# A change to a kernel

A Trainium2 kernel in Tile. Each change is traced through the code before it is run; then its result is given, and at the end why.

## The inputs

From the reference program:

~~~python
D_MODEL = 1024
BATCH = 1
SEQ = 1024
DEPTH = 1
CHUNK = 64
LEFT_CHUNKS = 8
BAND = (LEFT_CHUNKS + 1) * CHUNK
Q_BLOCK = 128
EPS = 1e-6
NEG = -1e30
A_HEADS = 8
A_HEAD_DIM = 64
A_WIDTH = A_HEADS * A_HEAD_DIM
REL_CLIP = 128
B_HEADS = 4
B_HEAD_DIM = 64
B_V_DIM = 2 * B_HEAD_DIM
B_QK_WIDTH = B_HEADS * 2 * B_HEAD_DIM
B_WIDTH = B_HEADS * B_V_DIM
T5_BUCKETS = 32
T5_MAX_DIST = 128
N_BRANCH = 2
D_FF = 2816
MIX_IN = 3 * A_WIDTH + 2 * B_QK_WIDTH + B_WIDTH + N_BRANCH * D_MODEL
SPLITS = list(np.cumsum([A_WIDTH, A_WIDTH, A_WIDTH, B_QK_WIDTH, B_QK_WIDTH, B_WIDTH]).tolist())
kernel_name = "hybrid_chunk_band_diff_attn_gated_macaron"
_drawn_inputs = setup_inputs
def setup_inputs(seed: int = 0) -> dict:
    key = jax.random.key(seed)
    ks = jax.random.split(key, 24)
    def dense(k, shape, fan_in):
        return jax.random.normal(k, shape, jnp.float32) * (fan_in ** -0.5)
    def gain(k, shape):
        return 1.0 + 0.05 * jax.random.normal(k, shape, jnp.float32)
    L = DEPTH
    return {
        "x": jax.random.normal(ks[0], (BATCH, SEQ, D_MODEL), jnp.float32),
        "ffn1_norm": gain(ks[1], (L, D_MODEL)),
        "ffn1_w_in": dense(ks[2], (L, D_MODEL, 2 * D_FF), D_MODEL),
        "ffn1_w_out": dense(ks[3], (L, D_FF, D_MODEL), D_FF),
        "mix_norm": gain(ks[4], (L, D_MODEL)),
        "w_mix_in": dense(ks[5], (L, D_MODEL, MIX_IN), D_MODEL),
        "b_gate": 0.02 * jax.random.normal(ks[6], (L, N_BRANCH * D_MODEL), jnp.float32),
        "rel_bias_a": 0.1 * jax.random.normal(ks[7], (L, A_HEADS, 2 * REL_CLIP + 1), jnp.float32),
        "lambda_q1": 0.1 * jax.random.normal(ks[8], (L, B_HEAD_DIM), jnp.float32),
        "lambda_k1": 0.1 * jax.random.normal(ks[9], (L, B_HEAD_DIM), jnp.float32),
        "lambda_q2": 0.1 * jax.random.normal(ks[10], (L, B_HEAD_DIM), jnp.float32),
        "lambda_k2": 0.1 * jax.random.normal(ks[11], (L, B_HEAD_DIM), jnp.float32),
        "subln_g": gain(ks[12], (L, B_V_DIM)),
        "t5_bias": 0.1 * jax.random.normal(ks[13], (B_HEADS, T5_BUCKETS), jnp.float32),
        "w_branch_a": dense(ks[14], (L, A_WIDTH, D_MODEL), A_WIDTH),
        "w_branch_b": dense(ks[15], (L, B_WIDTH, D_MODEL), B_WIDTH),
        "w_o": dense(ks[16], (L, D_MODEL, D_MODEL), D_MODEL),
        "ffn2_norm": gain(ks[17], (L, D_MODEL)),
        "ffn2_w_in": dense(ks[18], (L, D_MODEL, 2 * D_FF), D_MODEL),
        "ffn2_w_out": dense(ks[19], (L, D_FF, D_MODEL), D_FF),
        "final_norm": gain(ks[20], (D_MODEL,)),
    }
def setup_inputs(seed=0):
    import zlib
    import numpy as np
    out = dict(_drawn_inputs(seed))
    spreads = {}
    factors = {'b_gate': 8.0,
     'rel_bias_a': 8.0,
     'lambda_k1': 8.0,
     'lambda_q2': 8.0,
     'subln_g': 3.158,
     't5_bias': 2.675,
     'ffn2_norm': 3.146}
    for name, (base, spread) in spreads.items():
        noise = np.random.default_rng([zlib.crc32(name.encode()), seed]).standard_normal(out[name].shape)
        drawn = base * np.exp(spread * noise) if base else spread * noise
        out[name] = __import__('jax').numpy.asarray(drawn.astype(out[name].dtype))
    for name, factor in factors.items():
        out[name] = (out[name] * factor).astype(out[name].dtype)
    return out
~~~

## The kernel

This version passes the check below. Parts that the changes do not touch are left out, as marked.

~~~python
import math
from contextlib import ExitStack
import concourse.bass as bass
import concourse.tile as tile
from concourse import mybir
from concourse.masks import make_identity
from concourse._compat import with_exitstack
F32 = mybir.dt.float32
F32R = mybir.dt.float32r
AF = mybir.ActivationFunctionType
ALU = mybir.AluOpType
PSUM = bass.MemoryType.PSUM
DRAM = bass.MemoryType.DRAM
P = 128
S = 1024
D = 1024
NT = S // P
KT = D // P
HALF = 512
FF = 2816
NF = FF // P
NK = NF // 2
# ... lines 23 to 25 left out
EPS = 1e-6
BIG = 1e30
LAMBDA_INIT = 0.8 - 0.6 * math.exp(0.0)
QA, KA, VA, QB, KB, VB, GATE = 0, 512, 1024, 1536, 2048, 2560, 3072
T5_RUNS = [
    (-1023, -91, 15), (-90, -64, 14), (-63, -46, 13), (-45, -32, 12),
    (-31, -23, 11), (-22, -16, 10), (-15, -12, 9), (-11, -8, 8),
    (-7, -7, 7), (-6, -6, 6), (-5, -5, 5), (-4, -4, 4), (-3, -3, 3),
    (-2, -2, 2), (-1, -1, 1), (0, 0, 0), (1, 1, 17), (2, 2, 18), (3, 3, 19),
    (4, 4, 20), (5, 5, 21), (6, 6, 22), (7, 7, 23), (8, 11, 24),
# ... lines 36 to 42 stand in the diff
EB = 1152
@with_exitstack
def hybrid_layer_kernel(ctx, tc, x, ffn1_norm, ffn1_w_in, ffn1_w_out, mix_norm, w_mix_in,
                        b_gate, rel_bias_a, lambda_q1, lambda_k1, lambda_q2, lambda_k2,
                        subln_g, t5_bias, w_branch_a, w_branch_b, w_o, ffn2_norm,
                        ffn2_w_in, ffn2_w_out, final_norm, out):
    nc = tc.nc
    x, out = x[0], out[0]
    w_mix = w_mix_in[0]
    const = ctx.enter_context(tc.tile_pool(name="const", bufs=1))
    small = ctx.enter_context(tc.tile_pool(name="small", bufs=4))
    sb = ctx.enter_context(tc.tile_pool(name="sb", bufs=1))
    dram = ctx.enter_context(tc.tile_pool(name="dram", bufs=1, space=DRAM))
    def big(shape, name, dtype=F32R):
        return sb.tile(shape, dtype, tag="big", bufs=14, name=name)
    def raw_tile(shape, name="raw", dtype=F32):
        return sb.tile(shape, dtype, tag="raw", bufs=RAW, name=name)
    def unit(shape, name="unit"):
        return sb.tile(shape, F32R, tag="w", bufs=WU, name=name)
    def temp(shape, name="temp"):
        return sb.tile(shape, F32, tag="f", bufs=TF, name=name)
    def wtemp(shape, name, dtype=F32):
        return sb.tile(shape, dtype, tag="t", bufs=TT, name=name)
    def branch_unit(shape, name):
        return wtemp(shape, name, F32R)
    ident = const.tile([P, P], F32, name="ident")
    make_identity(nc, ident)
    junk = const.tile([P, HALF], mybir.dt.bfloat16, name="junk")
    neg_half = const.tile([P, 1], F32, name="neg_half")
    nc.vector.memset(neg_half, -0.5)
    def split(src, hi, lo, scale=None, on_pool=False):
        if scale is None:
            nc.scalar.copy(out=hi, in_=src)
        else:
            nc.scalar.activation(out=hi, in_=src, func=AF.Copy, scale=scale)
        h = hi.bitcast(F32)
        if scale is None:
            (nc.gpsimd if on_pool else nc.vector).tensor_tensor(out=lo, in0=src, in1=h, op=ALU.subtract)
        else:
            nc.vector.scalar_tensor_tensor(out=lo, in0=src, scalar=scale, in1=h,
                                           op0=ALU.mult, op1=ALU.subtract)
    def split_units(src, make=unit, on_pool=False):
        hi, lo = (make(list(src.shape), n) for n in ("whi", "wlo"))
        split(src, hi, lo, on_pool=on_pool)
        return hi, lo
    def add(out_, a, b, op=ALU.add):
        nc.vector.tensor_tensor(out=out_, in0=a, in1=b, op=op)
    def w_cols(w, c0, n, k0=0, nk=KT):
        return w.rearrange("(k p) f -> p k f", p=P)[:, k0:k0 + nk, c0:c0 + n]
    def load(src, tile_):
        nc.sync.dma_start(out=tile_, in_=src)
        return tile_
    def move(eng, dst, src):
        eng.dma_start(out=dst.bitcast(F32), in_=src.bitcast(F32))
    def mm3(ps, a, b, first, last, shared=False):
        nc.tensor.matmul(ps, a[0], b[0], start=first, stop=False, skip_group_check=shared)
        nc.tensor.matmul(ps, a[0], b[1], start=False, stop=False, skip_group_check=shared)
        nc.tensor.matmul(ps, a[1], b[0], start=False, stop=last, skip_group_check=shared)
    def load_gain(g, eng=nc.gpsimd):
# ... lines 102 to 109 stand in the diff
        return [xt[:, :HALF], xt[:, HALF:]]
    def store_rows(dst, xt):
        for d in range(2):
            nc.sync.dma_start(out=dst[:, d * HALF:(d + 1) * HALF], in_=xt[d])
    def rstd_row(xt):
        ssq = small.tile([P, 2], F32, tag="ssq", name="ssq")
        for d in range(2):
            nc.scalar.activation(out=junk, in_=xt[d], func=AF.Square,
                                 scale=D ** -0.5, accum_out=ssq[:, d:d + 1])
        v = small.tile([P, 1], F32, tag="v", name="v")
        nc.vector.scalar_tensor_tensor(out=v, in0=ssq[:, 0:1], scalar=EPS, in1=ssq[:, 1:2],
                                       op0=ALU.add, op1=ALU.add)
        return rsqrt(v)
# ... lines 123 to 168 stand in the diff
            add(t[name], a, b, ALU.subtract)
            return t[name]
        def get(name):
            if name == "T1":
                diff("T1", blocks["B12"], blocks["B11"])
            elif name == "T2":
                diff("T2", blocks["B22"], t["T1"])
            elif name == "T3":
# ... lines 177 to 183 stand in the diff
            self.ps, self.shape, self.sink, self.held, self.chains = ps, shape, sink, {}, {}
        def acc(self, m):
            name = PRODUCTS[m][2]
            first = name not in self.chains
            if first:
                n = math.prod(self.shape[1:])
                full = self.ps.tile([P, HALF], F32, tag="mm", bufs=6, name="prod")[:, :n]
                self.chains[name] = (full if len(self.shape) == 2 else
                                     full.rearrange("p (a b) -> p a b", a=self.shape[1]))
            return self.chains[name], first
        def after(self, m, p):
            def hold(name):
                self.held[name] = temp(self.shape, name)
                nc.scalar.copy(out=self.held[name], in_=p)
            def give(name, th, blk):
                h = self.held[name]
                add(h, p, h)
                self.sink(th, blk, h)
            if m in (0, 1, 3):
                hold(("c11", "c22", None, "c12")[m])
            elif m == 2:
                give("c11", 0, 0)
            elif m < 6:
# ... lines 207 to 242 stand in the diff
    def ffn_in(w_in, u, ps, extra=None):
        silu, hid = [], {}
        def put(name, i, src):
            nc.sync.dma_start(out=h_ops[name][i], in_=src)
        def hidden(j, th):
            i, odd = j // 2, j % 2
            if (th, odd) != (1, 0):
                put(("A11", "A22" if th else "A12")[odd], i, hid[j, th])
            if not (odd and th):
                return
            a11, a21, a12, a22 = (hid.pop(k) for k in ((j - 1, 0), (j - 1, 1), (j, 0), (j, 1)))
            s1, s2 = temp([P, HALF], "hs1"), temp([P, HALF], "hs2")
            add(s1, a21, a22)
            put("S1", i, s1)
            add(a21, a11, a21, ALU.subtract)
            put("S3", i, a21)
            add(s2, s1, a11, ALU.subtract)
# ... lines 260 to 301 stand in the diff
            for j0 in range(i0, i1, n):
                r = min(n, i1 - j0)
                b = raw_tile([P, 2, HALF], name) if n == 2 else big([P, 4, HALF], name, F32)
                nc.sync.dma_start(out=b[:, :r], in_=wv[int(name[1]) - 1][
                    :, j0:j0 + r, (int(name[2]) - 1) * HALF:int(name[2]) * HALF])
# ... lines 307 to 375 stand in the diff
    x_mix = drams(NT, [P, D], "xx")
    q_d = drams(8, [2, P, S], "q", F32R)
    k_d = drams(8, [2, P, S], "k", F32R)
    v_d = drams(2, [S, 2 * HALF], "v", F32R)
    g_d = drams(2 * KT, [P, S], "g")
    ta_d = drams(KT, [P, S], "ta")
    diag_a = dram.tile([A_HEADS, P, EA], F32, name="diag_a")
    diag_b = dram.tile([B_HEADS, P, EB], F32, name="diag_b")
    rows = lambda a: [a[t * P:(t + 1) * P, :] for t in range(NT)]
    gsub = const.tile([P, 1], F32, name="gsub")
    bg = const.tile([P, 16], F32, name="bg")
    neg_lam = const.tile([P, 1], F32, name="neg_lam")
    lams = []
    def setup(ps):
        def stage(shape, name):
            return sb.tile(shape, F32, tag="gain", bufs=1, name=name)
# ... lines 392 to 407 left out
        trb = ps.tile([P, 4, P], F32, tag="tr", bufs=2, name="trb")
# ... lines 409 to 412 left out
        def write_rows(diag, heads, length, src, e0, e1):
            r = P // heads
            for c in range(heads):
                nc.gpsimd.dma_start(out=diag[:, c * r:(c + 1) * r, e0:e1], in_=src)
# ... lines 417 to 422 left out
        tb = small.tile([P, 32], F32, tag="tb", bufs=1, name="tb")
        nc.gpsimd.dma_start(out=tb, in_=spread(t5_bias, B_HEADS, 32))
        for e0, e1 in ((0, EB - HALF), (EB - HALF, EB)):
            eb = stage([P, EB - HALF], "eb")
            for lo, hi, b in T5_RUNS:
                i0, i1 = max(lo + 1023, e0), min(hi + 1024, e1)
                if i0 < i1:
# ... lines 430 to 446 stand in the diff
            rw = [load(w_cols(w_mix, c0, HALF, 2 * r, 2), raw_tile([P, 2, HALF])) for r in range(4)]
            gets = [weight_ops({"B11": rw[q][:, :, :256], "B12": rw[q][:, :, 256:],
                                "B21": rw[2 + q][:, :, :256], "B22": rw[2 + q][:, :, 256:]},
                               [P, 2, 256]) for q in range(2)]
            def make_sink(a):
                def sink(th, blk, ap):
                    for s in range(2):
                        o = sb.tile([P, HALF], F32R, tag="f", bufs=TF, name="vo")
                        if br == 0:
                            hi = bass.AP(o.tensor, o.offset, [o.ap[0], [256, 2], [192, 2], [1, 64]])
                            lo = bass.AP(o.tensor, o[:, 64:65].offset, [o.ap[0], [256, 2], [64, 2], [1, 64]])
                            src = ap[:, s, :].rearrange("p (a b d) -> p a b d", a=2, b=2)
                        else:
                            hi, lo = (o.rearrange("p (h c d) -> p h c d", h=2, c=2)[:, :, c, :] for c in range(2))
                            src = ap[:, s, :].rearrange("p (h d) -> p h d", h=2)
                        split(src, hi, lo)
                        t = 4 * th + 2 * a + s
                        move(nc.sync, v_d[br][t * P:(t + 1) * P, blk * HALF:(blk + 1) * HALF], o)
                return sink
            ch = [Combine(ps, [P, 2, 256], make_sink(a)) for a in range(2)]
            for ms in ((0, 1), (2, 3), (4, 5), (6,)):
                ops = {}
                for a in range(2):
                    for m in ms:
                        an, bn, _ = PRODUCTS[m]
                        if a == 0:
                            ops[m] = [g(bn) for g in gets]
                        acc, first = ch[a].acc(m)
                        for s in range(2):
                            c = slice((2 * a + s) * P, (2 * a + s + 1) * P)
                            for k in range(4):
                                mm3(acc[:, s, :], [v[:, k, c] for v in u2[an]],
                                    [v[:, k % 2, :] for v in ops[m][k // 2]],
# ... lines 480 to 525 stand in the diff
    with tc.tile_pool(name="ps2", bufs=1, space=PSUM) as ps:
        e1, e2 = (small.tile([P, 1], F32, tag="le", bufs=2, name="le") for _ in range(2))
        nc.scalar.activation(out=e1, in_=lams[0], func=AF.Exp)
        nc.scalar.activation(out=e2, in_=lams[1], func=AF.Exp)
        nc.vector.tensor_tensor(out=e2, in0=e2, in1=e1, op=ALU.subtract)
        nc.vector.tensor_scalar(out=neg_lam, in0=e2, scalar1=-LAMBDA_INIT, scalar2=None, op0=ALU.add)
        def load_qkv(n):
            qs, ks, kl = (big([P, 2, S], name) for name in ("qs", "ks", "kl"))
            for c in range(2):
                half = slice(64 * c, 64 * c + 64)
                move(nc.sync, qs[half], q_d[n][c].rearrange("(h p) s -> p h s", p=64))
                for v, kt in enumerate((ks, kl)):
                    move(nc.sync, kt[half], k_d[n][v].rearrange("(h p) s -> p h s", p=64))
            vt = big([P, NT, 256], "vt")
# ... lines 540 to 634 left out
                wr = load(w_cols(w_branch_a[0], jj * 256, 256, 0, 4), sb.tile([P, 4, 256], F32, tag="gain", bufs=1, name="wa"))
# ... lines 636 to 646 left out
        def jobs_b(hb, filler):
            ctx_ = {}
            def job(i):
# ... lines 650 to 701 left out
                dg = small.tile([P, P], F32, tag="dg", bufs=3, name="dg")
                nc.gpsimd.tensor_tensor(out=dg, in0=ident, in1=rsqrt(v).to_broadcast([P, P]), op=ALU.mult)
                yield
                tr = ps.tile([P, 4, P], F32, tag="pt", bufs=2, name="try")
                nc.tensor.matmul(tr[:, 0, :], o1, dg, start=True, stop=True)
                c = slice(i * P, (i + 1) * P)
                split(tr[:, 0, :], y[:, 0, c], y[:, 1, c], scale=gsub)
            return [job(i) for i in range(NT)]
        jobs, nbs = [], []
        for pr in range(4):
            jobs += jobs_a(pr)
        filler = branch_a()
        due = [0]
        for hb in range(4):
            jobs += jobs_b(hb, filler)
        run(jobs)
# ... lines 718 to 770 stand in the diff
            o = raw_tile([P, D], "o")
            r = rstd_row(xt)
            for d in range(2):
                c = slice(d * HALF, (d + 1) * HALF)
                nc.vector.scalar_tensor_tensor(out=o[:, c], in0=xt[d], scalar=r, in1=gain_f[:, c],
                                               op0=ALU.mult, op1=ALU.mult)
                nc.sync.dma_start(out=out[t * P:(t + 1) * P, c], in_=o[:, c])
        def early2():
            for t in range(4):
                finish2(t, halves(load(x_part[t], raw_tile([P, D], "xt"))))
# ... lines 781 to 787 stand in the diff
_OUTS = [((1, S, D), 'float32')]
def kernel(**inputs):
    import numpy as _np
    import concourse.bacc as _bacc
    import concourse.tile as _tile
    from concourse import mybir as _mybir
    from concourse.bass_utils import run_bass_kernel_spmd as _run
    nc = _bacc.Bacc("TRN2", target_bir_lowering=False, num_devices=1)
    arrays, args = {}, []
    for name in _INS:
        a = _np.ascontiguousarray(inputs[name])
        arrays[f"in_{name}_dram"] = a
        args.append(nc.dram_tensor(f"in_{name}_dram", a.shape, _mybir.dt.from_np(a.dtype), kind="ExternalInput").ap())
    for i, (shape, dtype) in enumerate(_OUTS):
# ... lines 802 to 808 left out
~~~

## The check

Each version is built for the chip and then run in the instruction-level simulator with its race detector on. The run must end, and the outputs must be finite and agree with the reference within bounds. A version can fail by a data race, a semaphore race, a deadlock, NaN or inf, wrong values, a read of memory that it has not written, or a refusal by the build. The simulator fills memory that was never written with NaN and refuses most reads of bytes that still belong to an earlier tile. Tile gives a tile its slot at its first write; tiles of one tag take their slots in the order in which the code first writes them, while other ready work may be reordered; a deadlock over slots is found when the kernel is built.

## Change 1, to the kernel above

~~~diff
--- before.py
+++ after.py
@@ -36,7 +36,6 @@
     (12, 15, 25), (16, 22, 26), (23, 31, 27), (32, 45, 28), (46, 128, 29),
 ]
 RAW, WU, TF, TT = 6, 18, 10, 3
-SPARE = ("T3", "N4", "B22")
 WA = 640
 EA = 768
 WB = 1024
@@ -102,8 +101,8 @@
         t = sb.tile([P, D], F32, tag="gain", bufs=1, name="gain")
         eng.dma_start(out=t, in_=g.partition_broadcast(P))
         return t
-    def rsqrt(v):
-        r = small.tile([P, 1], F32, tag="r", name="r")
+    def rsqrt(v, tag="r", bufs=4):
+        r = small.tile([P, 1], F32, tag=tag, bufs=bufs, name="r")
         nc.gpsimd.tensor_tensor(out=r, in0=v, in1=neg_half, op=ALU.pow)
         return r
     def halves(xt):
@@ -123,46 +122,54 @@
     PRODUCTS = (("A11", "B11", "q"), ("S1", "T1", "r"), ("A12", "B21", "s"), ("S2", "T2", "q"),
                 ("S4", "B22", "r"), ("S3", "T3", "q"), ("A22", "N4", "q"))
     U_OPS = ("A11", "A12", "S1", "S2", "S3", "S4", "A22")
-    def new_u():
-        return {n: tuple(big([P, 4, HALF], f"{n}{c}") for c in "hl") for n in U_OPS}
-    def norm_pair(pr, xt, gain, u, ps, on_vector=False):
-        diag = []
-        for h in range(2):
-            r = rstd_row(xt[h])
-            dg = small.tile([P, P], F32, tag="dg", bufs=3, name="dg")
-            nc.vector.tensor_scalar(out=dg, in0=ident, scalar1=r, scalar2=None, op0=ALU.mult)
-            diag.append(dg)
-            for d in range(2):
-                c = slice(d * HALF, (d + 1) * HALF)
-                (nc.vector if on_vector else nc.gpsimd).tensor_tensor(
-                    out=xt[h][d], in0=xt[h][d], in1=gain[:, c], op=ALU.mult)
-        c = slice(pr * P, (pr + 1) * P)
-        def block(h, d):
+    def new_u(names):
+        return {n: tuple(big([P, 4, HALF], f"{n}{c}") for c in "hl") for n in names}
+    class Row:
+        def __init__(self, x):
+            self.x = x
+            self.ssq = small.tile([P, 2], F32, tag="rsq", bufs=10, name="rsq")
+        def take(self, d, gain, eng=nc.gpsimd):
+            nc.scalar.activation(out=junk, in_=self.x[d], func=AF.Square, scale=D ** -0.5,
+                                 accum_out=self.ssq[:, d:d + 1])
+            eng.tensor_tensor(out=self.x[d], in0=self.x[d], in1=gain[:, d * HALF:(d + 1) * HALF], op=ALU.mult)
+        def factor(self):
+            v = small.tile([P, 1], F32, tag="v", name="v")
+            nc.vector.scalar_tensor_tensor(out=v, in0=self.ssq[:, 0:1], scalar=EPS, in1=self.ssq[:, 1:2],
+                                           op0=ALU.add, op1=ALU.add)
+            self.r = rsqrt(v, "rr", 10)
+        def diag(self):
+            self.dg = small.tile([P, P], F32, tag="dg", bufs=3, name="dg")
+            nc.vector.tensor_scalar(out=self.dg, in0=ident, scalar1=self.r, scalar2=None, op0=ALU.mult)
+        def block(self, d, ps):
             tr = ps.tile([P, 4, P], F32, tag="tr", bufs=2, name="tr")
             for k in range(4):
-                nc.tensor.matmul(tr[:, k, :], xt[h][d][:, k * P:(k + 1) * P], diag[h],
-                                 start=True, stop=True)
+                nc.tensor.matmul(tr[:, k, :], self.x[d][:, k * P:(k + 1) * P], self.dg, start=True, stop=True)
             return tr
-        def put(name, src, on_pool=False):
-            hi, lo = u[name]
-            split(src, hi[:, :, c], lo[:, :, c], on_pool=on_pool)
+    def put(u, name, t, src, on_pool=False):
+        hi, lo = (v[:, :, t * P:(t + 1) * P] for v in u[name])
+        split(src, hi, lo, on_pool=on_pool)
+    def norm0(t, row0, u, ps):
+        row0.diag()
+        for d, name in enumerate(("A11", "A12")):
+            put(u, name, t, row0.block(d, ps))
+    def norm1(t, row0, row1, u, ps):
+        row1.diag()
+        row0.diag()
         a21 = temp([P, 4, P], "a21")
-        nc.scalar.copy(out=a21, in_=block(1, 0))
-        a22 = block(1, 1)
+        nc.scalar.copy(out=a21, in_=row1.block(0, ps))
+        a22 = row1.block(1, ps)
         s1 = temp([P, 4, P], "s1")
         add(s1, a22, a21)
-        put("A22", a22)
-        a11 = block(0, 0)
-        put("A11", a11)
+        put(u, "A22", t, a22)
+        a11 = row0.block(0, ps)
         s2, s3, s4 = (temp([P, 4, P], f"s{n}") for n in (2, 3, 4))
         add(s2, s1, a11, ALU.subtract)
         add(s3, a11, a21, ALU.subtract)
-        a12 = block(0, 1)
-        put("A12", a12)
+        a12 = row0.block(1, ps)
         add(s4, a12, s2, ALU.subtract)
-        for n, s in (("S1", s1), ("S2", s2), ("S4", s4), ("S3", s3)):
-            put(n, s, n in ("S4", "S3"))
-    def weight_ops(blocks, shape, on_pool=()):
+        for n, v in (("S1", s1), ("S2", s2), ("S4", s4), ("S3", s3)):
+            put(u, n, t, v, n in ("S4", "S3"))
+    def weight_ops(blocks, shape):
         t = {}
         def diff(name, a, b):
             t[name] = wtemp(shape, name)
@@ -177,7 +184,7 @@
                 diff("T3", blocks["B22"], blocks["B12"])
             elif name == "N4":
                 diff("N4", blocks["B21"], t["T2"])
-            return split_units(t[name] if name in t else blocks[name], on_pool=name in on_pool)
+            return split_units(t[name] if name in t else blocks[name])
         return get
     class Combine:
         def __init__(self, ps, shape, sink):
@@ -207,36 +214,40 @@
                 give(*(("c12", 0, 1), ("c22", 1, 1))[m - 4])
             else:
                 self.sink(1, 0, p)
-    def weights(w, c1, c2, on_pool=()):
-        r1, r2 = (load(w_cols(w, c, P), raw_tile([P, KT, P])) for c in (c1, c2))
-        return weight_ops({"B11": r1[:, :4], "B21": r1[:, 4:], "B12": r2[:, :4], "B22": r2[:, 4:]},
-                          [P, 4, P], on_pool)
     later = []
     def flush():
         while later:
             later.pop()()
-    def strassen_t(get, u, ps, make_sink, pieces=1):
-        n = HALF // pieces
-        ops = {}
-        for piece in range(pieces):
-            c = slice(piece * n, (piece + 1) * n)
-            ch = Combine(ps, [P, n], make_sink(piece * n, n))
-            def product(m, c=c, ch=ch):
-                an, bn, _ = PRODUCTS[m]
-                if bn not in ops:
-                    ops[bn] = get(bn)
-                acc, first = ch.acc(m)
-                for k in range(4):
-                    mm3(acc, [v[:, k, :] for v in ops[bn]], [v[:, k, c] for v in u[an]],
-                        first and k == 0, k == 3, not first)
-                ch.after(m, acc)
-            for m in range(len(PRODUCTS) - 1):
-                product(m)
-                if m == 0:
+    class Pair:
+        def __init__(self, w, c1, c2, u, ps, sink):
+            self.w, self.c, self.u = w, (c1, c2), u
+            self.sums = Combine(ps, [P, HALF], sink)
+            self.todo = list(range(len(PRODUCTS)))
+        def product(self, m, get):
+            an, bn, _ = PRODUCTS[m]
+            w = get(bn)
+            acc, first = self.sums.acc(m)
+            for k in range(4):
+                mm3(acc, [v[:, k, :] for v in w], [v[:, k, :] for v in self.u[an]],
+                    first and k == 0, k == 3, not first)
+            self.sums.after(m, acc)
+        def load(self, n):
+            return load(w_cols(self.w, self.c[n], P), raw_tile([P, KT, P]))
+        def head(self):
+            r1 = self.load(0)
+            get = weight_ops({"B11": r1[:, :4], "B21": r1[:, 4:]}, [P, 4, P])
+            for m in (0, 2):
+                self.product(m, get)
+                self.todo.remove(m)
+        def rest(self):
+            r1, r2 = (self.load(n) for n in range(2))
+            get = weight_ops({"B11": r1[:, :4], "B21": r1[:, 4:], "B12": r2[:, :4], "B22": r2[:, 4:]},
+                             [P, 4, P])
+            for n, m in enumerate(self.todo[:-1]):
+                self.product(m, get)
+                if n == 0:
                     flush()
-            later.append(lambda product=product: product(len(PRODUCTS) - 1))
-            if piece < pieces - 1:
-                yield
+            later.append(lambda: self.product(self.todo[-1], get))
     def run_all(gen):
         for _ in gen:
             pass
@@ -260,42 +271,42 @@
             put("S2", i, s2)
             add(a12, a12, s2, ALU.subtract)
             put("S4", i, a12)
-        for j in range(NF):
+        def make_sink(j):
+            keep = {}
+            def sink(th, blk, ap):
+                if blk == 0:
+                    dst = temp([P, HALF], "gate") if th else ap
+                    silu.append(nc.scalar.activation(out=dst, in_=ap, func=AF.Silu))
+                    ap = dst
+                keep[th, blk] = ap
+                if (th, 0) in keep and (th, 1) in keep:
+                    hid[j, th] = h = keep[th, 1]
+                    nc.vector.tensor_tensor(out=h, in0=h, in1=keep[th, 0], op=ALU.mult)
+                    hidden(j, th)
+            return sink
+        pairs = [Pair(w_in, j * P, FF + j * P, u, ps, make_sink(j)) for j in range(NF)]
+        for p in pairs[:3]:
+            p.head()
+            yield
+        for j, p in enumerate(pairs):
             if j == 4 and extra:
                 with tc.issue_after(silu[-1].ins):
                     extra(ps)
-            def make_sink(c0, n, j=j):
-                keep = {}
-                def sink(th, blk, ap):
-                    if blk == 0:
-                        dst = temp([P, n], "gate") if th else ap
-                        silu.append(nc.scalar.activation(out=dst, in_=ap, func=AF.Silu))
-                        ap = dst
-                    keep[th, blk] = ap
-                    if (th, 0) in keep and (th, 1) in keep:
-                        h = keep[th, 1]
-                        if n == HALF:
-                            hid[j, th] = h
-                        elif (j, th) not in hid:
-                            hid[j, th] = temp([P, HALF], "hid")
-                        nc.vector.tensor_tensor(out=h if n == HALF else hid[j, th][:, c0:c0 + n], in0=h,
-                                                in1=keep[th, 0], op=ALU.mult)
-                        if c0 + n == HALF:
-                            hidden(j, th)
-                return sink
-            yield from strassen_t(weights(w_in, j * P, FF + j * P, () if j else SPARE),
-                                  u, ps, make_sink, 1 if j else 2)
-    OUT_PRODUCTS = (("A11", "B11", "q", 0, 0, False), ("S1", "T1", "r", 1, 1, False),
-                    ("S2", "T2", "q", 0, 1, False), ("S4", "B22", "r", 0, 1, True),
-                    ("S3", "T3", "q", 1, 1, True), ("A12", "B21", "s", 0, 0, True),
-                    ("A22", "N4", "q", 1, 0, True))
-    BLOCK_LOADS = {(0, 0): (("B11", 0, 8),), (0, 1): (("B11", 8, 11), ("B12", 0, 4)),
-                   (0, 3): (("B12", 4, 8),), (0, 7): (("B12", 8, 11),),
-                   (1, 0): (("B22", 0, 4),), (1, 4): (("B22", 4, 8),), (1, 8): (("B22", 8, 11),),
-                   (3, 0): (("B21", 0, 4),), (3, 4): (("B21", 4, 8),), (3, 8): (("B21", 8, 11),)}
-    def ffn_out(w_out, x_src, x_dst, ps, early, late):
+            p.rest()
+    OUT = {"P1": ("A11", "B11", "q", 0, 0), "P2": ("A12", "B21", "s", 0, 0), "P3": ("S4", "B22", "r", 0, 1),
+           "P4": ("A22", "N4", "q", 1, 0), "P5": ("S1", "T1", "r", 1, 1), "P6": ("S2", "T2", "q", 0, 1),
+           "P7": ("S3", "T3", "q", 1, 1)}
+    FFN_ORDER = ("P1", "P5", "P6", "P3", "P7", "P2", "P4")
+    WO_ORDER = ("P1", "P2", "P6", "P5", "P3", "P7", "P4")
+    FFN_LOADS = {(0, 0): (("B11", 0, 8),), (0, 1): (("B11", 8, 11), ("B12", 0, 4)),
+                 (0, 3): (("B12", 4, 8),), (0, 7): (("B12", 8, 11),),
+                 (1, 0): (("B22", 0, 4),), (1, 4): (("B22", 4, 8),), (1, 8): (("B22", 8, 11),),
+                 (3, 0): (("B21", 0, 4),), (3, 4): (("B21", 4, 8),), (3, 8): (("B21", 8, 11),)}
+    WO_LOADS = {(0, 0): (("B11", 0, 4), ("B21", 0, 4), ("B12", 0, 4), ("B22", 0, 4))}
+    def out_projection(w_out, operand, order, loads, scale, x_src, x_dst, ps, early, mid, late):
         wv = w_out.rearrange("(i two p) d -> two p i d", two=2, p=P)
-        blocks, banks, begun = {}, {}, set()
+        nk = wv.shape[2]
+        blocks, banks, begun, complete = {}, {}, set(), set()
         rows = [[[None, None] for _ in range(4)] for _ in range(2)]
         def load_block(name, i0, i1):
             n = 2 if name == "B11" else 4
@@ -307,69 +318,95 @@
                 for i in range(r):
                     blocks[name, j0 + i] = b[:, i, :]
         def weight(name, i):
-            if name in ("T1", "T2"):
-                t = blocks["B11", i]
-                add(t, blocks["B12" if name == "T1" else "B22", i], t, ALU.subtract)
+            b11, b12, b21, b22 = (blocks.get((n, i)) for n in ("B11", "B12", "B21", "B22"))
+            if order == WO_ORDER and name == "T2":
+                add(b11, b12, b11, ALU.subtract)
+                t2 = wtemp([P, HALF], "T2")
+                add(t2, b22, b11, ALU.subtract)
+                add(b21, b21, t2, ALU.subtract)
+                return t2
+            if order == FFN_ORDER and name in ("T1", "T2"):
+                add(b11, b12 if name == "T1" else b22, b11, ALU.subtract)
             elif name == "T3":
-                t = blocks["B12", i]
-                add(t, blocks["B22", i], t, ALU.subtract)
-            else:
-                t = blocks["B21" if name == "N4" else name, i]
-            return t
+                add(b12, b22, b12, ALU.subtract)
+            return {"B11": b11, "T1": b11, "T2": b11, "B21": b21, "N4": b21, "B22": b22, "T3": b12}[name]
         def prepare(th, dh):
             for t in range(4):
-                if th == 0:
-                    if t % 2 == 0 and rows[0][t][1 - dh] is None:
-                        xu = big([P, 2, 2, HALF], "x", F32)
-                        for n in range(4):
-                            rows[0][t + n // 2][n % 2] = xu[:, n // 2, n % 2, :]
-                elif dh:
-                    rows[1][t][1] = temp([P, HALF], "xc")
-                elif t % 2 == 0:
-                    xu = raw_tile([P, 2, HALF], "xc")
-                    rows[1][t][0], rows[1][t + 1][0] = xu[:, 0, :], xu[:, 1, :]
-        for m, (an, bn, chain, th, dh, done) in enumerate(OUT_PRODUCTS):
+                if th:
+                    rows[1][t][dh] = sb.tile([P, HALF], F32, tag="w", bufs=WU, name="xc")
+                elif t % 2 == 0 and rows[0][t][1 - dh] is None:
+                    xu = big([P, 2, 2, HALF], "x", F32)
+                    for n in range(4):
+                        rows[0][t + n // 2][n % 2] = xu[:, n // 2, n % 2, :]
+                load(x_src[4 * th + t][:, dh * HALF:(dh + 1) * HALF], rows[th][t][dh])
+        for m, name in enumerate(order):
+            an, bn, chain, th, dh = OUT[name]
             first = chain not in banks
             c = slice(dh * HALF, (dh + 1) * HALF)
             if first:
                 banks[chain] = [ps.tile([P, HALF], F32, tag=tag, bufs=n, name="po") for tag, n in
                                 (("mm", 6), ("mm", 6)) + ((("mm", 6),) * 2 if chain == "q" else (("tr", 2),) * 2)]
-            for i in range(NK):
-                if (m, i) in BLOCK_LOADS:
-                    for args in BLOCK_LOADS[m, i]:
-                        load_block(*args)
-                if m:
-                    ha = temp([P, HALF], "ha")
-                else:
-                    if i % 4 == 0:
-                        h4 = big([P, 4, HALF], "ha", F32)
-                    ha = h4[:, i % 4, :]
-                a = split_units(load(h_ops[an][i], ha))
+            for i in range(nk):
+                for args in loads.get((m, i), ()):
+                    load_block(*args)
+                a = split_units(operand(an, i))
                 w = split_units(weight(bn, i))
-                if bn == "B21":
-                    n4 = blocks["B21", i]
-                    add(n4, n4, blocks["B11", i], ALU.subtract)
+                if order == FFN_ORDER and bn == "B21":
+                    add(blocks[bn, i], blocks[bn, i], blocks["B11", i], ALU.subtract)
                 for t in range(4):
                     mm3(banks[chain][t], [v[:, t * P:(t + 1) * P] for v in a], w,
-                        first and i == 0, i == NK - 1, not first)
+                        first and i == 0, i == nk - 1, not first)
                 if m == 0 and i == 0:
                     flush()
-                if i == 5 and (th, dh) not in begun:
+                if i == (nk - 1) // 2 and (th, dh) not in begun:
                     begun.add((th, dh))
                     prepare(th, dh)
-                    for t in range(4):
-                        load(x_src[4 * th + t][:, c], rows[th][t][dh])
+            done = (th, dh) not in [OUT[o][3:] for o in order[m + 1:]]
             for t in range(4):
                 xt = rows[th][t][dh]
-                nc.vector.scalar_tensor_tensor(out=xt, in0=banks[chain][t], scalar=0.5, in1=xt,
+                nc.vector.scalar_tensor_tensor(out=xt, in0=banks[chain][t], scalar=scale, in1=xt,
                                                op0=ALU.mult, op1=ALU.add)
                 if done and not th:
                     nc.sync.dma_start(out=x_dst[t][:, c], in_=xt)
-            if m == 5:
-                early()
-        late(rows[1])
+            if done:
+                complete.add((th, dh))
+                if th == 0 and (0, 1 - dh) in complete:
+                    early()
+                elif th:
+                    (mid if dh else late)(rows[1])
     def drams(n, shape, name, dtype=F32):
         return [dram.tile(shape, dtype, name=f"{name}{i}") for i in range(n)]
+    def stored(name, i):
+        if name != "A11":
+            return load(h_ops[name][i], temp([P, HALF], "ha"))
+        if i % 4 == 0:
+            stored.tile = big([P, 4, HALF], "ha", F32)
+        return load(h_ops[name][i], stored.tile[:, i % 4, :])
+    def renorm(x_dst, gain, u, ps, projection):
+        row0, row1 = [], []
+        def early():
+            u.update(new_u(("A11", "A12")))
+            for t in range(4):
+                row0.append(Row(halves(load(x_dst[t], raw_tile([P, D], "xt")))))
+            for t in range(4):
+                for d in range(2):
+                    row0[t].take(d, gain)
+                row0[t].factor()
+                norm0(t, row0[t], u, ps)
+        def mid(rows):
+            for t in range(4):
+                row1.append(Row(rows[t]))
+                nc.sync.dma_start(out=x_dst[4 + t][:, HALF:], in_=rows[t][1])
+                row1[t].take(1, gain)
+        def late(rows):
+            u.update(new_u([n for n in U_OPS if n not in u]))
+            for t in range(4):
+                nc.sync.dma_start(out=x_dst[4 + t][:, :HALF], in_=rows[t][0])
+                row1[t].take(0, gain)
+                row1[t].factor()
+                next(projection, None)
+                norm1(t, row0[t], row1[t], u, ps)
+        return early, mid, late
     h_ops = {n: drams(NK, [P, HALF], f"h{n}") for n in U_OPS}
     x_part = drams(NT, [P, D], "xp")
     x_mid = drams(NT, [P, D], "xm")
@@ -430,17 +467,24 @@
                     negate(eb[:, i0 - e0:i1 - e0], tb[:, b:b + 1].to_broadcast([P, i1 - i0]))
             write_rows(diag_b, B_HEADS, EB, eb[:, :e1 - e0], e0, e1)
     with tc.tile_pool(name="ps1", bufs=1, space=PSUM) as ps:
-        u = new_u()
+        u = new_u(U_OPS)
+        gain = load_gain(ffn1_norm[0], nc.scalar)
         ffn1 = ffn_in(ffn1_w_in[0], u, ps, setup)
-        for pr in range(4):
-            xt = [raw_tile([P, D], "xt") for _ in range(2)]
-            for h in range(2):
-                load(rows(x)[pr + 4 * h], xt[h])
-            if pr == 0:
-                gain = load_gain(ffn1_norm[0], nc.scalar)
-            norm_pair(pr, [halves(v) for v in xt], gain, u, ps, pr == 0)
-            if pr == 1:
-                next(ffn1)
+        row0, row1 = [], []
+        for t in range(4):
+            row0.append(Row(halves(load(rows(x)[t], raw_tile([P, D], "xt")))))
+            for d in range(2):
+                row0[t].take(d, gain, nc.gpsimd if t in (1, 2) else nc.vector)
+            row0[t].factor()
+            norm0(t, row0[t], u, ps)
+        for t in range(4):
+            next(ffn1, None)
+            row1.append(Row([sb.tile([P, HALF], F32, tag="w", bufs=WU, name="xt") for _ in range(2)]))
+            for d in range(2):
+                load(rows(x)[4 + t][:, d * HALF:(d + 1) * HALF], row1[t].x[d])
+                row1[t].take(d, gain)
+            row1[t].factor()
+            norm1(t, row0[t], row1[t], u, ps)
         run_all(ffn1)
         u2 = {}
         def project_v(br, c0):
@@ -480,46 +524,39 @@
                                     first and s == 0 and k == 0, k == 3, not (first and s == 0))
                         ch[a].after(m, acc)
         def qk_sink(n):
-            def make_sink(c0, w):
-                def sink(th, blk, ap):
-                    hi = sb.tile([P, w], F32R, tag="f", bufs=TF, name="qkh")
-                    own = (th, blk) != (1, 0)
-                    lo = ap if own else temp([P, w], "qkl")
-                    split(ap, hi, lo, scale=-0.125 if blk == 0 else None)
-                    lo = lo.bitcast(F32R)
-                    for c, v in enumerate((hi, lo)):
-                        move(nc.sync, (k_d if blk else q_d)[n][c, :, th * HALF + c0:th * HALF + c0 + w], v)
-                return sink
-            return make_sink
+            def sink(th, blk, ap):
+                hi = sb.tile([P, HALF], F32R, tag="f", bufs=TF, name="qkh")
+                own = (th, blk) != (1, 0)
+                lo = ap if own else temp([P, HALF], "qkl")
+                split(ap, hi, lo, scale=-0.125 if blk == 0 else None)
+                lo = lo.bitcast(F32R)
+                for c, v in enumerate((hi, lo)):
+                    move(nc.sync, (k_d if blk else q_d)[n][c, :, th * HALF:(th + 1) * HALF], v)
+            return sink
         def gate_sink(j):
-            def make_sink(c0, w):
-                def sink(th, blk, ap):
-                    dst = ap if (th, blk) != (1, 0) else temp([P, w], "sig")
-                    nc.scalar.activation(out=dst, in_=ap, func=AF.Sigmoid, bias=bg[:, KT * blk + j:KT * blk + j + 1])
-                    nc.sync.dma_start(out=g_d[KT * blk + j][:, th * HALF + c0:th * HALF + c0 + w], in_=dst)
-                return sink
-            return make_sink
+            def sink(th, blk, ap):
+                dst = ap if (th, blk) != (1, 0) else temp([P, HALF], "sig")
+                nc.scalar.activation(out=dst, in_=ap, func=AF.Sigmoid, bias=bg[:, KT * blk + j:KT * blk + j + 1])
+                nc.sync.dma_start(out=g_d[KT * blk + j][:, th * HALF:(th + 1) * HALF], in_=dst)
+            return sink
         def mixer_in():
+            pairs = []
             for n in range(8):
                 q0, k0 = (QA, KA) if n < 4 else (QB, KB)
-                yield from strassen_t(weights(w_mix, q0 + (n % 4) * P, k0 + (n % 4) * P, () if n else SPARE),
-                                      u2, ps, qk_sink(n), 1 if n else 2)
+                pairs.append(Pair(w_mix, q0 + (n % 4) * P, k0 + (n % 4) * P, u2, ps, qk_sink(n)))
+            pairs += [Pair(w_mix, GATE + j * P, GATE + D + j * P, u2, ps, gate_sink(j)) for j in range(KT)]
+            for p in pairs[:4]:
+                p.head()
+                yield
+            for n, p in enumerate(pairs):
+                p.rest()
                 if n < 2:
                     flush()
                     project_v(n, (VA, VB)[n])
-            for j in range(KT):
-                yield from strassen_t(weights(w_mix, GATE + j * P, GATE + D + j * P), u2, ps, gate_sink(j))
         gain = load_gain(mix_norm[0])
-        def late1(rows1):
-            for t, xt in enumerate(rows1):
-                store_rows(x_mid[4 + t], xt)
-            u2.update(new_u())
-            for t, xt in enumerate(rows1):
-                norm_pair(t, [halves(load(x_mid[t], raw_tile([P, D], "xt"))), xt], gain, u2, ps)
-                if t == 1:
-                    next(mix)
         mix = mixer_in()
-        ffn_out(ffn1_w_out[0], rows(x), x_mid, ps, lambda: None, late1)
+        out_projection(ffn1_w_out[0], stored, FFN_ORDER, FFN_LOADS, 0.5, rows(x), x_mid, ps,
+                       *renorm(x_mid, gain, u2, ps, mix))
         run_all(mix)
         flush()
     ys = []
@@ -718,53 +755,35 @@
         for _ in filler:
             pass
     with tc.tile_pool(name="ps3", bufs=1, space=PSUM) as ps:
-        def cols(v, g):
-            return v.rearrange("p (h c) -> p h c", h=2)[:, :, g * 256:(g + 1) * 256]
-        m0 = [big([P, 4, HALF], f"m0{c}") for c in "hlhl"]
-        m1 = [big([P, 4, HALF], f"m0{c}") for c in "hlhl"]
-        ms = [[], []]
+        mo = {n: big([P, 4, HALF], f"m{n}", F32) for n in U_OPS}
         for jj in range(KT // 2):
             wr = load(w_cols(w_branch_b[0], jj * 256, 256, 0, 4), raw_tile([P, 4, 256]))
-            for j in (2 * jj, 2 * jj + 1):
-                w = split_units(wr[:, :, (j % 2) * P:(j % 2 + 1) * P], branch_unit)
-                for g in range(2):
-                    gl = load(cols(g_d[KT + j], g), temp([P, 2, 256], "gl"))
-                    ta = load(cols(ta_d[j], g), temp([P, 2, 256], "tA"))
-                    pb = ps.tile([P, HALF], F32, tag="mm", bufs=6, name="pb").rearrange("p (h c) -> p h c", h=2)
+            for odd in range(2):
+                j = 2 * jj + odd
+                w = split_units(wr[:, :, odd * P:(odd + 1) * P], branch_unit)
+                for th in range(2):
+                    c = slice(th * HALF, (th + 1) * HALF)
+                    gl = load(g_d[KT + j][:, c], temp([P, HALF], "gl"))
+                    ta = load(ta_d[j][:, c], temp([P, HALF], "tA"))
+                    pb = ps.tile([P, HALF], F32, tag="mm", bufs=6, name="pb")
                     for k in range(4):
-                        mm3(pb, [v[:, k, :] for v in w], [cols(ys[4 + k][:, v, :], g) for v in range(2)],
-                            k == 0, k == 3)
+                        mm3(pb, [v[:, k, :] for v in w], [ys[4 + k][:, v, c] for v in range(2)], k == 0, k == 3)
                     nc.vector.tensor_tensor(out=gl, in0=pb, in1=gl, op=ALU.mult)
-                    nc.vector.tensor_tensor(out=gl, in0=gl, in1=ta, op=ALU.add)
-                    m = ([m0[2 * (j // 4) + c][:, j % 4, :] for c in range(2)] if g == 0 else
-                         [m1[2 * (j // 4) + c][:, j % 4, :] for c in range(2)])
-                    split(gl.rearrange("p h c -> p (h c)"), *m)
-                    ms[g].append(m)
+                    if (odd, th) == (0, 1):
+                        a21 = ta
+                    else:
+                        m = mo["A12" if odd and not th else "A22" if odd else "A11"][:, jj, :]
+                    add(a21 if (odd, th) == (0, 1) else m, gl, ta)
+            a11, a12, a22, s1, s2, s3, s4 = (mo[n][:, jj, :] for n in ("A11", "A12", "A22", "S1", "S2", "S3", "S4"))
+            add(s1, a21, a22)
+            add(s2, s1, a11, ALU.subtract)
+            nc.gpsimd.tensor_tensor(out=s3, in0=a11, in1=a21, op=ALU.subtract)
+            nc.gpsimd.tensor_tensor(out=s4, in0=a12, in1=s2, op=ALU.subtract)
         gain = load_gain(ffn2_norm[0])
         u3 = {}
         ffn2 = ffn_in(ffn2_w_in[0], u3, ps)
-        for g in range(2):
-            toks = [2 * g + 4, 2 * g, 2 * g + 5, 2 * g + 1]
-            xt = {t: load(x_mid[t], raw_tile([P, D], "xt")) for t in toks}
-            for dh in range(2):
-                c = slice(dh * HALF, (dh + 1) * HALF)
-                for group in ([toks] if (g, dh) != (1, 1) else [toks[:2], toks[2:]]):
-                    po = {t: ps.tile([P, HALF], F32, tag="mm", bufs=6, name="po") for t in group}
-                    for k in range(KT):
-                        w = split_units(load(w_o[0][k * P:(k + 1) * P, c], wtemp([P, HALF], "wr")))
-                        for t in group:
-                            n = 2 * (t // 4) + t % 2
-                            mm3(po[t], [v[:, n * P:(n + 1) * P] for v in ms[g][k]], w, k == 0, k == KT - 1)
-                    for t in group:
-                        nc.vector.tensor_tensor(out=xt[t][:, c], in0=po[t], in1=xt[t][:, c], op=ALU.add)
-                        if dh == 1:
-                            nc.sync.dma_start(out=x_mix[t], in_=xt[t])
-                            if t < 4:
-                                if not u3:
-                                    u3.update(new_u())
-                                norm_pair(t, [halves(xt[t]), halves(xt[t + 4])], gain, u3, ps)
-                                if t == 3:
-                                    next(ffn2)
+        out_projection(w_o[0], lambda n, i: mo[n][:, i, :], WO_ORDER, WO_LOADS, 1.0, x_mid, x_mix, ps,
+                       *renorm(x_mix, gain, u3, ps, ffn2))
         run_all(ffn2)
         gain_f = load_gain(final_norm)
         def finish2(t, xt):
@@ -781,7 +800,8 @@
         def late2(rows1):
             for t, xt in enumerate(rows1):
                 finish2(4 + t, xt)
-        ffn_out(ffn2_w_out[0], x_mix, x_part, ps, early2, late2)
+        out_projection(ffn2_w_out[0], stored, FFN_ORDER, FFN_LOADS, 0.5, x_mix, x_part, ps,
+                       early2, lambda rows1: None, late2)
 _INS = ['x', 'ffn1_norm', 'ffn1_w_in', 'ffn1_w_out', 'mix_norm', 'w_mix_in', 'b_gate', 'rel_bias_a',
         'lambda_q1', 'lambda_k1', 'lambda_q2', 'lambda_k2', 'subln_g', 't5_bias', 'w_branch_a',
         'w_branch_b', 'w_o', 'ffn2_norm', 'ffn2_w_in', 'ffn2_w_out', 'final_norm']
~~~

### Trace

1. Hunks in diff order.
 - `SPARE` goes, and so does its `on_pool` use in `weight_ops`.
 - `rsqrt` takes a tag and a buffer count.
 - `Row`, `put`, `norm0`, `norm1` replace `norm_pair`: tags `rsq` (10), `rr` (10), `dg` (3), PSUM `tr` (2).
 - `Pair` replaces `strassen_t`, with `head` (products 0 and 2) and `rest`; PSUM tag `mm` (6), tags `raw`, `w`, `t`, `f`.
 - `ffn_in` runs three heads, then every `rest`.
 - `ffn_out` becomes `out_projection`, with two orders; output rows of the second half move to tag `w`.
 - `stored` and `renorm` are new.
 - The first norm is split into two loops; `row1` tiles use tag `w`.
 - `mixer_in` runs four heads, then `rest` and `project_v`.
 - `ps3` builds seven `mo` tiles of tag `big`, and w_o goes through `out_projection`.

2. Names. `SPARE` has no remaining printed user. `rsqrt(v)` keeps its default for `rstd_row`. `rsqrt` runs on gpsimd over SBUF operands only. `put` on Pool passes `s3`/`s4`, which are `temp` tiles in SBUF, so GpSimd never meets PSUM there. `a22` and `a11` are PSUM, but `put` gets only `a22` of them and leaves `on_pool` false. `add(s1, a22, a21)` has one PSUM input because `a21` was copied out. `s2` reads `s1` and PSUM `a11`; `s4` reads PSUM `a12` and `s2`. The Trainium skill's PSUM page allows a VectorE instruction one PSUM tensor input, and each of these has one.

3. Does `Row` scale before it squares? `take` issues Square on `self.x[d]` first and the multiply by `gain` into the same bytes afterwards; Tile tracks that WAR. `factor` reads both `ssq` columns after both `take` calls. In `renorm`, `mid` takes column 1 and `late` column 0, and `factor` follows. The store of `rows[t][1]` is written before `take(1, gain)`, so DRAM receives the ungained row. Closed.

4. `rsq`: four `row0` plus four `row1` are live, 8 of 10. `rr` likewise.

5. First `ps1` loop. `norm0` for t = 0..3 fills all columns of A11 and A12. Then `next(ffn1)` runs head 0, reading A11 (m=0) and A12 (m=2) in full: written. t=1 and t=2 run heads 1 and 2. At t=3 the generator resumes past its three heads, and nothing in the code after them yields. Is that a trouble? `ffn_in` after the heads contains `p.rest()` and, at j == 4, `extra(ps)`; no `yield` stands there. So the fourth `next(ffn1, None)` would run all 22 rests before `norm1(3, ...)`, with S1..S4 and A22 lacking columns 384:512.

6. That count needs checking against generator semantics. First `next` runs to the yield after head 0; second to the yield after head 1; third to the yield after head 2; fourth leaves the loop `for p in pairs[:3]` and enters `for j, p in enumerate(pairs)`. The loop is `for t in range(4): next(ffn1, None)`, called before `norm1` in each trip. At t=3 the call therefore runs to StopIteration, and the default `None` swallows it. The products of `rest` read `v[:, k, :]`, all 512 columns, of S1, which `norm1` has filled only for t = 0, 1, 2.

7. Does anything in the code fill those columns earlier? `put(u, n, t, ...)` writes columns `t * P:(t + 1) * P`; for t=3 that is 384:512, and this call stands after the `next`. `u = new_u(U_OPS)` only allocates. Nothing else printed writes `u`. So pair 0's first rest product, m=1, reads `u["S1"]` hi with columns 384:512 unwritten in program order. Tile tracks dependencies as traced, so the later write becomes a WAR behind the read, not a producer. The read is of bytes that were never written. This is certain on every schedule, provided the kernel builds.

8. The same pattern in the other users. In `renorm.late`, `next(projection, None)` also runs four times. For `ffn2` (three heads) the fourth call again runs everything before `norm1(3)`. For `mix`, four heads exist, so four calls stop exactly after head 3, and `run_all(mix)` continues with complete operands. The count of four heads there suits the loop; three in `ffn_in` does not.

9. PSUM slots for `mix`. Each head opens chain `q` for m=0 through `acc`, and this bank stays in `self.chains` until m=6. After four heads 4 of the 6 `mm` banks are held (s banks are given back after m=2). `pairs[0].rest()` adds r, making 5, and `flush()` ends pair 0's q. Three q banks, of pairs 1, 2, 3, remain.

10. `project_v(0, VA)` then starts with `ms = (0, 1)`: a=0 opens q and r, a=1 opens q and r. That is 4 more against 3 free. The fourth, a=1's r, waits for a release. Could one come? a=0's r is last read at m=4 in `give("c12", ...)`, which needs `held["c12"]`, a `temp` of tag `f`. That tile's first write comes after a=1's `c22` hold in code order, and that hold copies from the blocked r. Pairs 1..3 release q only at m=6 after `give("c22", ...)`, whose hold reads an r bank first written after the blocked one. So no slot is ever released: a cycle over `mm`.

11. Which is met first? A slot cycle is found while the kernel is built, before any simulated read. Step 7's read would be met only at run time. Does the early exhaustion of `ffn1` alter step 10? It does not: `ffn1` ends with one product left in `later`, and `out_projection` flushes it at m=0, i=0; all its banks are released before the mixer heads.

12. Remaining places. `WO_ORDER`: `big` holds seven `mo`, three blocks and two `x`, 12 of 14; `early` comes after P3, when A11, A12, S1, S2 and S4 are spent, so four more fit. `late` needs 10 beside those 4, 14 in all, with the `mo` tiles and blocks spent. In `FFN_ORDER`, `early` comes after P2, when all six B11 raw tiles are done. WO's T2 is `B22 - T1` and N4 is `B21 - T2`, matching `weight_ops`.

13. Weighing. Two faults stand: operands read before their last quarter is written (steps 6 and 7), and an `mm` cycle of three held q banks plus four new chains against six slots (steps 9 and 10). The second is certain under the first-write order and belongs to the build, so it should be met first. The forecast is a deadlock, with an unwritten read as the next candidate.

Verdict before the run: it deadlocks (chance of passing: 3 in 100).

### Result

The version deadlocked.

~~~text
DeadlockException: Deadlock detected!
Tile wa_12097 (needed by I-12098, InstDMACopy from kernel.py::92) is waiting for a slot of tag 'gain' of pool 'sb' (bufs=1); all of that tag's slots are held by wa_11515.
Tile qs_9521 (needed by I-9524, InstDMACopy from kernel.py::95) is waiting for a slot of tag 'big' of pool 'sb' (bufs=14); all of that tag's slots are held by A11h_5499, A11l_5500, A12h_5501, A12l_5502, A22h_5873, A22l_5874, S1h_5865, S1l_5866, S2h_5867, S2l_5868, S3h_5869, S3l_5870, S4h_5871, S4l_5872.
Tile prod_6479 (needed by I-6480, InstMatmult from kernel.py::97) is waiting for a slot of tag 'mm' of pool 'ps1' (bufs=6); all of that tag's slots are held by prod_5983, prod_6078, prod_6173, prod_6386, prod_6425, prod_6452.
Tile whi_6806 (needed by I-6808, InstTensorCopy from kernel.py::74) is waiting for a slot of tag 'w' of pool 'sb' (bufs=18); all of that tag's slots are held by whi_6415, whi_6421, whi_6506, whi_6510, whi_6646, whi_6650, whi_6689, whi_6695, whi_6800, wlo_6416, wlo_6422, wlo_6507, wlo_6511, wlo_6647, wlo_6651, wlo_6690, wlo_6696, wlo_6801.
Tile raw_7493 (needed by I-7494, InstDMACopy from kernel.py::92) is waiting for a slot of tag 'raw' (without tag= or offset=, a tile's tag is its name) of pool 'sb' (bufs=6); all of that tag's slots are held by raw_6874, raw_6876, raw_6989, raw_6991, raw_6993, raw_6995.
Tile T3_6941 (needed by I-6942, InstTensorTensor from kernel.py::88) is waiting for a slot of tag 't' of pool 'sb' (bufs=3); all of that tag's slots are held by N4_6804, T1_6878, T2_6899.
If the tiles on a line above must be live at the same time, raise bufs= for their tag or give some of them another tag.
  line 824, in kernel: with _tile.TileContext(nc, schedule_with_timeline_sim=True) as tc:
~~~

## Trying a fix

Steps 9 and 10 found it: `prod_6479` is a=1's `r`; `prod_5983`, `prod_6078` and `prod_6173` are pairs 1 to 3's `q`; `prod_6386`, `prod_6425` and `prod_6452` are `project_v`'s. It needs five banks, so those pairs must finish first. Steps 6 to 8's missing fourth `ffn_in` head is mended too.

~~~diff
--- before.py
+++ after.py
@@ -286,5 +286,5 @@
             return sink
         pairs = [Pair(w_in, j * P, FF + j * P, u, ps, make_sink(j)) for j in range(NF)]
-        for p in pairs[:3]:
+        for p in pairs[:4]:
             p.head()
             yield
@@ -551,7 +551,7 @@
             for n, p in enumerate(pairs):
                 p.rest()
-                if n < 2:
+                if n in (3, 4):
                     flush()
-                    project_v(n, (VA, VB)[n])
+                    project_v(n - 3, (VA, VB)[n - 3])
         gain = load_gain(mix_norm[0])
         mix = mixer_in()
~~~

After pair 3 and `flush()` no pair holds a bank, so the four chains of `project_v` and one `s` use five of six. Four heads make the fourth `next` stop before any `rest`. The new load is on tag `f`: four gates and five `norm1` temps make nine of ten, and `hidden(1, 1)` also peaks at nine. Four `q` and one `r` fit in `mm`. A fault in unprinted lines, or in numbers never yet simulated, remains the main risk. Chance of passing: 84 in 100.

The patched version passed the check.

The run passed: with `project_v` moved and the fourth `yield` in place, the version builds and its values hold; it was not run on a chip. The `mm` cycle is cured. Given up is the place of `project_v` after pairs 0 and 1. "Those pairs must finish first" is too strong: one open `q` plus five makes six. The `pairs[:4]` hunk was not tested alone.

## Why change 1 failed

What decides it is the rule stated with the check: tiles of one tag are first written in code order. A bank wanted later in the code cannot be taken before the one that waits, so an open chain that closes only through such a bank never frees its slot. Before the change, `strassen_t` left only its last product in `later`, and the `flush()` under `if n < 2:` closed that chain before `project_v` began.

The second fault has its own rule: a `next` runs the generator to its following `yield` or to its end, and a read traced before a write does not wait for it. The old loop called `next(ffn1)` once, after `pr == 1`, for a piece of 256 columns that were already written.

On a chip. The build stops while the instructions are being ordered, so no program exists and nothing reaches a chip.

The trace in hindsight. The forecast was right. Steps 9 and 10 decided it: three `q` banks held and "4 more against 3 free", which agrees with six holders and one waiter in the message.

The result settles the order weighed in step 11: the build stopped first. The second fault, steps 5 to 8, was never run by itself. The code supports it: `ffn_in` yields three times, its callers call `next` four times, and the fourth call runs every `rest` before `norm1` writes columns 384:512. The patched version does not have it, since its loop over `pairs[:4]` yields a fourth time. What that needs is the `yield`; the fourth head that comes with it also fits the slots.

To carry over. When a change opens accumulation chains early and leaves them open across other work, add the banks still held at each later call to the most chains that call has open at once, and compare with the tag's `bufs`; where the sum is greater, a held bank must be able to close without a bank first written after the one that waits. When a generator is stepped from a fixed loop, count its yields against the `next` calls, and check that what each call runs reads only what the code before it has written.
